# A change to a kernel

A Trainium2 kernel in raw Bass. Each change is traced through the code before it is run; then its result is given, and at the end why.

## The inputs

From the reference program:

~~~python
D_MODEL = 1024
BATCH = 1
SEQ = 512
DEPTH = 1
HEAD_DIM = 64
FOX_HEADS = 8
FOX_W = FOX_HEADS * HEAD_DIM
CONV_WIDTH = 512
CONV_K = 3
NSA_HEADS = 8
NSA_KV_GROUPS = 2
NSA_W = NSA_HEADS * HEAD_DIM
NSA_KV_W = NSA_KV_GROUPS * HEAD_DIM
CMP_LEN = 32
CMP_STRIDE = 16
SEL_LEN = 64
SEL_TOP = 16
WIN = 512
Q_BLOCK = 128
D_FF = 2816
FFN_CONV_K = 3
N_BRANCH = 3
EPS = 1e-6
NEG_INF = -1e30
FORCE_BONUS = 1e4
IN_SIZES = (D_MODEL, D_MODEL, D_MODEL,
            FOX_W, FOX_W, FOX_W, FOX_HEADS,
            CONV_WIDTH, CONV_WIDTH, CONV_WIDTH,
            NSA_W,
            NSA_KV_W, NSA_KV_W,
            NSA_KV_W, NSA_KV_W,
            NSA_KV_W, NSA_KV_W,
            NSA_HEADS * 3)
IN_DIM = sum(IN_SIZES)
FOX_F_OFFSET = 3 * D_MODEL + 3 * FOX_W
kernel_name = 'hybrid_fox_shortconv_nsa_block'
~~~

The reference program's inputs, by name, type and shape:

~~~text
x: float32 [1, 512, 1024]
norm_mix_g: float32 [1, 1024]
w_in: float32 [1, 1024, 7456]
b_in: float32 [1, 7456]
cmp_pe_k: float32 [1, 32, 64]
cmp_w1_k: float32 [1, 2048, 64]
cmp_w2_k: float32 [1, 64, 64]
cmp_pe_v: float32 [1, 32, 64]
cmp_w1_v: float32 [1, 2048, 64]
cmp_w2_v: float32 [1, 64, 64]
sc_conv_w: float32 [1, 3, 512]
w_br_a: float32 [1, 512, 1024]
w_br_b: float32 [1, 512, 1024]
w_br_c: float32 [1, 512, 1024]
w_o: float32 [1, 1024, 1024]
norm_ffn_g: float32 [1, 1024]
w_up: float32 [1, 1024, 5632]
ffn_conv_w: float32 [1, 3, 2816]
w_down: float32 [1, 2816, 1024]
norm_final_g: float32 [1024]
~~~

## The kernel

This version passes the check below. Parts that the changes do not touch are left out, as marked.

~~~python
import concourse.bass as bass
from concourse import mybir
from contextlib import ExitStack
D_MODEL = 1024
SEQ = 512
HEAD_DIM = 64
FOX_HEADS = 8
NSA_HEADS = 8
BR_W = 512
D_FF = 2816
CMP_LEN = 32
CMP_STRIDE = 16
EPS = 1e-6
NEG = -8e30
SCALE = HEAD_DIM ** -0.5
P128 = 128
KT = D_MODEL // P128
QT = SEQ // P128
FT = D_FF // P128
PAIRS = FOX_HEADS // 2
CH = KT * P128
O_GA, O_GB, O_GC = 0, D_MODEL, 2 * D_MODEL
O_FQ = 3 * D_MODEL
O_FK = O_FQ + BR_W
O_FV = O_FK + BR_W
O_FF = O_FV + BR_W
O_CB = O_FF + FOX_HEADS
O_CC = O_CB + BR_W
O_CX = O_CC + BR_W
O_NQ = O_CX + BR_W
O_KC = O_NQ + BR_W
O_VC, O_KS, O_VS, O_KW, O_VW = (O_KC + P128 * n for n in range(1, 6))
O_NG = O_VW + P128
C_GATE = 0
C_FQ, C_FK = 24, 28
C_CB, C_CC, C_CX = 32, 36, 40
C_NQ = 44
C_NK = 48
C_SC = 52
C_GMIX, C_GFFN = 64, 72
C_PEK = 80
N_COLS1 = C_PEK + CMP_LEN
C_FFN = 0
C_PEV = 3 * FT
# ... lines 45 to 49 left out
N_FOX, T_FOX = 7, 7
N_CMP, T_CMP = N_FOX + 6 * PAIRS, T_FOX + 6 * PAIRS
N_NSA, T_NSA = N_CMP + 2, T_CMP + 2
N_MIX, T_MIX = N_NSA + 8 * PAIRS, T_NSA + 10 * PAIRS
N_WO, T_WO = N_MIX + 6, T_MIX + 10
N_UP, T_UP = N_WO + 8, T_WO + 8
N_DN, T_DN = N_UP + 2 * FT, T_UP + 2 * FT
N_END = N_DN + FT - 1
NSA_TILES = (0, 1, 2, 3, 5, 6, 7, 9)
Z_FOX = (1, 1)
Z_CMP = tuple(z + 3 * PAIRS for z in Z_FOX)
Z_NSA = tuple(z + 1 for z in Z_CMP)
Z_MIX = tuple(z + 5 * PAIRS for z in Z_NSA)
Z_WO = tuple(z + 5 for z in Z_MIX)
Z_UP = tuple(z + 4 for z in Z_WO)
MIX_ORDER = (("gc", 6), ("yc", 0), ("yc", 2), ("gc", 7), ("yc", 4), ("yc", 6))
N_BLK = SEQ // CMP_STRIDE
CZ_W = 2 * N_BLK + 2
HALF_R = CMP_STRIDE // 2
P_LEN = [P128 * (i + 1) for i in range(QT)]
P_OFF = [0, 128, 384, 768]
P_ALL = sum(P_LEN)
T_LEN = [SEQ - P128 * j for j in range(QT)]
T_OFF = [0, 512, 1024, 896]
def hybrid_block(nc, x, norm_mix_g, w_in, b_in, cmp_pe_k, cmp_w1_k, cmp_w2_k, cmp_pe_v, cmp_w1_v,
                 cmp_w2_v, sc_conv_w, w_br_a, w_br_b, w_br_c, w_o, norm_ffn_g, w_up, ffn_conv_w,
                 w_down, norm_final_g, out):
    F = mybir.dt.float32
    R = mybir.dt.float32r
    ACT = mybir.ActivationFunctionType
    ALU = mybir.AluOpType
    AX = mybir.AxisListType
    ds = bass.ds
    w_in, b_in = w_in[0], b_in[0]
    w_o, w_up, w_down = w_o[0], w_up[0], w_down[0]
    w_br = [w_br_a[0], w_br_b[0], w_br_c[0]]
    with ExitStack() as ctx:
        def sb(name, shape, dt=F, scope=ctx):
            return scope.enter_context(nc.sbuf_tensor(name, shape, dt))
        def sem(name):
            return ctx.enter_context(nc.semaphore(name))
        raw = sb("raw", [P128, 2, CH])
        w_hi = sb("w_hi", [P128, 2, CH], R)
        w_lo = sb("w_lo", [P128, 2, CH], R)
        with ExitStack() as s:
            y_out = sb("y_out", [P128, QT, D_MODEL], F, s)
            last_raw = sb("last_raw", [P128, D_MODEL], F, s)
            last_hi = sb("last_hi", [P128, D_MODEL], R, s)
            last_lo = sb("last_lo", [P128, D_MODEL], R, s)
        h_hi = sb("h_hi", [P128, KT, SEQ], R)
# ... lines 100 to 105 left out
        stat = sb("stat", [P128, 4, 4])
# ... lines 107 to 117 left out
            x2_t = sb("x2_t", [P128, QT, D_MODEL], F, s)
# ... lines 119 to 190 left out
        x2 = sb("x2", [P128, KT, SEQ], F, ffn)
        with ExitStack() as s:
            x_r = sb("x_r", [P128, QT, D_MODEL], F, s)
        act_hi = sb("act_hi", [P128, FT, SEQ], R, ffn)
        act_lo = sb("act_lo", [P128, FT, SEQ], R, ffn)
# ... lines 196 to 201 left out
        g_out = sb("g_out", [P128, D_MODEL], F, ffn)
        ffn.close()
        S = [ctx.enter_context(nc.psum_tensor(f"s_bank{n}", [P128, SEQ], F)) for n in range(5)]
        O = ctx.enter_context(nc.psum_tensor("o_bank", [P128, SEQ], F))
        Z = [ctx.enter_context(nc.psum_tensor(f"z_bank{n}", [P128, SEQ], F)) for n in range(2)]
        banks = [*S, O, *Z]
        cum_dram = nc.dram_tensor("cum_scratch", [FOX_HEADS, SEQ], F, kind="Internal").ap()
# ... lines 209 to 211 left out
        tile_done = sem("tile_done")
# ... lines 213 to 249 left out
        pv_done = sem("pv_done")
        o_hi_done = sem("o_hi_done"); o_lo_done = sem("o_lo_done")
        o_saved = sem("o_saved"); o_sum = sem("o_sum"); o_mid = sem("o_mid")
        cz_ready = sem("cz_ready"); hid_done = sem("hid_done"); hid_ready = sem("hid_ready"); hid_sum = sem("hid_sum")
        gelu_done = sem("gelu_done")
        cmp_done = sem("cmp_done"); cmp_hi = sem("cmp_hi"); cmp_lo = sem("cmp_lo")
        c_scored = sem("c_scored"); c_step = sem("c_step"); c_exp = sem("c_exp")
        c_ready = sem("c_ready"); c_t = sem("c_t"); c_t_hi = sem("c_t_hi"); c_t_lo = sem("c_t_lo")
        alibi_ready = sem("alibi_ready"); alibi_scaled = sem("alibi_scaled")
        mix_done = sem("mix_done"); gb_used = sem("gb_used")
        mix_hi = sem("mix_hi"); mix_lo = sem("mix_lo")
        xr_loaded = sem("xr_loaded"); xr_t = sem("xr_t"); xr_copied = sem("xr_copied");
        xg_hi = sem("xg_hi"); xg_lo = sem("xg_lo"); sq_done = sem("sq_done"); acc_done = sem("acc_done")
        ss_done = sem("ss_done"); rs_sqrt = sem("rs_sqrt"); rs_ready = sem("rs_ready")
        u_ready = sem("u_ready"); u_w2 = sem("u_w2"); u_step = sem("u_step"); u_silu = sem("u_silu")
        uv_done = sem("uv_done"); act_hi_done = sem("act_hi_done"); act_lo_done = sem("act_lo_done")
        down_done = sem("down_done"); x2_turned = sem("x2_turned"); x2_kept = sem("x2_kept")
        last_loaded = sem("last_loaded"); last_hi_done = sem("last_hi_done"); last_lo_done = sem("last_lo_done")
        y_added = sem("y_added"); y_sqd = sem("y_sqd"); y_ms = sem("y_ms"); y_sqrt = sem("y_sqrt"); y_rs = sem("y_rs")
        g_loaded = sem("g_loaded")
        y_gained = sem("y_gained"); y_low = sem("y_low"); y_high = sem("y_high"); y_stored = sem("y_stored")
        neg_pre = sem("neg_pre")
        c_red = sem("c_red"); c_half = sem("c_half")
        eps_ready = sem("eps_ready")
        N_CONST = 16
        x_bank = [S[4], O, Z[0], S[3], S[0], S[1], S[2], Z[1]]
        v2_bank = x_bank[0:QT]
        def pt_part(tile, b):
            if b < 4:
                return tile[:, b // 2, SEQ * (b % 2):SEQ * (b % 2) + SEQ], S[b][:, :]
            return tile[:, :, 2 * SEQ:P_ALL], S[4][:, :].rearrange("p (a q) -> p a q", a=2)
        block = ctx.enter_context(nc.Block())
        w_k = w_in.rearrange("(k p) n -> p k n", p=P128)
        up_k = w_up.rearrange("(k p) n -> p k n", p=P128)
        wo_k = w_o.rearrange("(k p) n -> p k n", p=P128)
        def load_v2_part(queue, n, logits):
            k0, k1 = V2_K[n]
            to = raw[:, n % 2, 0:V2_W * (k1 - k0)].rearrange("p (k m) -> p k m", m=V2_W)
            if logits:
                cols, done = ((V2_V, O_FF, FOX_HEADS), (V2_V + FOX_HEADS, O_NG, 3 * NSA_HEADS)), lg_loaded[n]
            else:
                cols, done = ((0, O_VS, P128), (P128, O_VW, P128)), raw_loaded[n % 2]
            for c, o, m in cols:
                queue.dma_start(to[:, :, c:c + m], w_k[:, k0:k1, o:o + m]).then_inc(done, 16)
        @block.sync
        def _(sp):
            def view(slot, k):
                return raw[:, slot, :].rearrange("p (k m) -> p k m", k=k)
            def raw_free(n):
                if not isinstance(n, int) or n >= 2:
                    sp.wait_ge(lo_split, n - 1)
            def load8(n, slot, src, col):
                raw_free(n)
                for h in range(2):
                    sp.dma_start(view(slot, KT)[:, 4 * h:4 * h + 4, :],
                                 src[:, 4 * h:4 * h + 4, ds(col, P128)]).then_inc(raw_loaded[slot], 16)
            def load_nq(n, slot, t):
                raw_free(n)
                for g in range(2):
                    sp.dma_start(view(slot, KT)[:, :, 64 * g:64 * g + 64],
                                 w_k[:, :, ds(O_NQ + 256 * g + HEAD_DIM * t, HEAD_DIM)]).then_inc(raw_loaded[slot], 16)
            def load_ab(n, slot, m):
                raw_free(n)
                for b in range(2):
                    sp.dma_start(view(slot, KT)[:, 4 * b:4 * b + 4, :],
                                 w_br[b].rearrange("(k p) n -> p k n", p=P128)[:, :, ds(P128 * m, P128)]) \
                        .then_inc(raw_loaded[slot], 16)
# ... lines 317 to 323 left out
            def load_v2(n, logits):
                load_v2_part(sp, n, logits)
# ... lines 326 to 335 left out
            def load_v(n):
                raw_free(n)
                for kk in range(2):
                    sp.dma_start(view(n % 2, 2)[:, kk, :], w_k[:, 2 * (n - N_V2) + kk, O_FV:O_FF]).then_inc(raw_loaded[n % 2], 16)
# ... lines 340 to 360 left out
            sp.wait_ge(cum_stored, 16)
            def fox_loads(i, last):
                n = N_FOX + 6 * i
                def load_w1(b):
                    for s in range(2):
                        for h in range(2):
                            sp.dma_start(w1[64 * s:64 * s + 64, b, ds(2 * i, 2), h, :],
                                         (cmp_w1_k, cmp_w1_v)[b][0].rearrange("(h s r d) m -> h s d r m", h=2, s=2, d=HEAD_DIM)
                                         [h, s, :, ds(2 * i, 2), :]).then_inc(w1_loaded, 16)
# ... lines 370 to 397 left out
            def load_yc(n, m):
                raw_free(n)
                for g in range(2):
                    sp.dma_start(view(n % 2, 4)[64 * g:64 * g + 64, :, :],
                                 w_br[2].rearrange("(g t d) n -> g d t n", g=2, d=HEAD_DIM)[g, :, :, P128 * m:P128 * (m + 2)]) \
                        .then_inc(raw_loaded[n % 2], 16)
# ... lines 404 to 414 left out
            for m in range(KT):
                load8(n, n % 2, wo_k, P128 * m)
                n += 1
            with sp.Fori(0, FT) as i:
                load8(N_UP + 2 * i, 1, up_k, P128 * i)
                load8(N_UP + 2 * i + 1, 0, up_k, D_FF + P128 * i)
            def load_down(n, slot, j):
                raw_free(n)
                for h in range(2):
                    sp.dma_start(view(slot, 2)[:, h, :], w_down[ds(P128 * j, P128), BR_W * h:BR_W * h + BR_W]) \
                        .then_inc(raw_loaded[slot], 16)
            load_down(N_DN, 1, 0)
            load_down(N_DN + 1, 0, 1)
            sp.wait_ge(tile_done, T_DN)
            sp.dma_start(last_raw[:, :], w_down[P128 * (FT - 1):P128 * FT, :]).then_inc(last_loaded, 16)
            with sp.Fori(1, FT // 2 - 1) as i:
                load_down(N_DN + 2 * i, 1, 2 * i)
                load_down(N_DN + 2 * i + 1, 0, 2 * i + 1)
            load_down(N_END - 1, (N_END - 1) % 2, FT - 2)
            sp.dma_start(g_out[:, :], norm_final_g.rearrange("(a n) -> a n", a=1).to_broadcast([P128, D_MODEL])).then_inc(g_loaded, 16)
            out_v = out[0].rearrange("(t p) n -> p t n", p=P128)
            for t in range(QT):
                for h, done in enumerate((y_low, y_high)):
                    sp.wait_ge(done, t + 1)
                    cols = slice(BR_W * h, BR_W * h + BR_W)
                    sp.dma_start(out_v[:, t, cols], y_out[:, t, cols]).then_inc(y_stored, 16)
            sp.wait_ge(y_stored, 32 * QT)
        @block.gpsimd
        def _(pool):
            def split_lo(slot, n, wide=CH):
                pool.wait_ge(hi_split, n + 1)
                pool.tensor_tensor(w_lo[:, slot, 0:wide], raw[:, slot, 0:wide], w_hi[:, slot, 0:wide].bitcast(F), ALU.subtract) \
                    .then_inc(lo_split, 1)
            pool.memset(rows1[:, HEAD_DIM:P128], 0.0).then_inc(rows_zero, 1)
            pool.memset(rows2[:, HEAD_DIM:P128], 0.0).then_inc(rows_zero, 1)
            pool.memset(ident[:, :], 0.0).then_inc(consts, 1)
            pool.memset(ones[:, :], 1.0).then_inc(consts, 1)
            pool.wait_ge(consts, 1)
            pool.affine_select(out=ident[:, :], in_=ident[:, :], compare_op=ALU.not_equal, fill=1.0,
                               base=0, pattern=[[-1, P128]], channel_multiplier=1).then_inc(consts, 1)
            pool.memset(tri[:, :], 0.0).then_inc(consts, 1)
            pool.memset(f_one[:, :], 1.0).then_inc(consts, 1)
            pool.memset(c_mask[:, :, :, :], 1.0).then_inc(consts, 1)
            pool.iota(c_bias[:, :, :, :], [[-P128, QT], [0, 2], [CMP_STRIDE, CMP_LEN]], base=CMP_LEN - 1,
                      channel_multiplier=-1, allow_small_or_imprecise_dtypes=True).then_inc(consts, 1)
            pool.wait_ge(consts, 7)
            pool.affine_select(out=tri[:, :], in_=tri[:, :], compare_op=ALU.is_ge, fill=NEG,
                               base=0, pattern=[[-1, P128]], channel_multiplier=1).then_inc(consts, 1)
            pool.affine_select(out=c_mask[:, :, :, :], in_=c_mask[:, :, :, :], compare_op=ALU.is_ge, fill=0.0,
                               base=1 - CMP_LEN, pattern=[[P128, QT], [0, 2], [-CMP_STRIDE, CMP_LEN]],
                               channel_multiplier=1).then_inc(consts, 1)
            for a in range(2):
# ... lines 467 to 475 left out
            def split_lo_v2(n):
                split_lo(n % 2, n, V2_W * (V2_K[n][1] - V2_K[n][0]))
# ... lines 478 to 506 left out
            for a in range(2):
                pool.iota(alibi[:, a, :], [[1, SEQ]], base=P128 - SEQ, channel_multiplier=-1,
                          allow_small_or_imprecise_dtypes=True).then_inc(alibi_ready, 1)
            pool.wait_ge(alibi_ready, 2)
            pool.affine_select(out=alibi[:, :, :], in_=alibi[:, :, :], compare_op=ALU.is_ge, fill=64 * NEG,
                               base=SEQ - P128, pattern=[[0, 2], [-1, SEQ]], channel_multiplier=1).then_inc(alibi_ready, 1)
            with pool.Fori(0, (N_END - 1 - N_NSA - 2) // 2) as i:
                split_lo(1, N_NSA + 2 * i + 2)
                split_lo(0, N_NSA + 2 * i + 3)
            pool.wait_ge(last_hi_done, 1)
            pool.tensor_tensor(last_lo[:, :], last_raw[:, :], last_hi[:, :].bitcast(F), ALU.subtract).then_inc(last_lo_done, 1)
            split_lo(1, N_END - 1)
        @block.tensor
        def _(pe):
            def mm3(out, w, r, first, last):
                pe.matmul(out, w[0], r[0], start=first, stop=False)
                pe.matmul(out, w[0], r[1], start=False, stop=False)
                return pe.matmul(out, w[1], r[0], start=False, stop=last)
            def wt(slot, k, k_tiles=KT, m=0):
                wide = CH // k_tiles
                o = k * wide + m
                return w_hi[:, slot, o:o + P128], w_lo[:, slot, o:o + P128]
            def project(slot, z, n, z_count, act=(h_hi, h_lo), ready=None):
                pe.wait_ge(z_free[z], z_count)
                pe.wait_ge(lo_split, n + 1)
                for k in range(KT):
                    if ready:
                        pe.wait_ge(ready, k + 1)
                    mm = mm3(Z[z][:, :], wt(slot, k), (act[0][:, k, :], act[1][:, k, :]), k == 0, k == KT - 1)
                mm.then_inc(tile_done, 1)
            def branch(slot, z, n, z_count, br, k0):
                pe.wait_ge(z_free[z], z_count)
                pe.wait_ge(lo_split, n + 1)
                for k in range(PAIRS):
                    mm = mm3(Z[z][:, :], wt(slot, k0 + k), (br_hi[:, br + k, :], br_lo[:, br + k, :]), k == 0, k == PAIRS - 1)
                mm.then_inc(tile_done, 1)
            def scores(kh, kl, pair, saved=None):
                def qk(tiles, done=scored):
                    for part in range(3):
                        for a, i, place in tiles:
                            rows, toks = slice(64 * a, 64 * a + 64), slice(P128 * i, P128 * i + P128)
                            bank, col = place
                            mm = pe.matmul(S[bank][:, col:col + P_LEN[i]], (q_hi, q_hi, q_lo)[part][rows, toks],
                                           (kh, kl, kh)[part][rows, 0:P_LEN[i]], start=(part == 0), stop=(part == 2))
                            if part == 2 and i != 2:
                                mm.then_inc(done if i == 1 else scored, 1)
                t3 = ((0, 3, (4, 0)), (1, 3, (2, 0)))
                t2 = ((0, 2, (1, 0)), (1, 2, (3, 0)))
# ... lines 555 to 572 left out
            def transposes(pair):
                def pt(a, j, bank, col):
                    for i in range(j, QT):
                        mm = pe.transpose(S[bank][:, col + P128 * (i - j):col + P128 * (i - j + 1)],
                                          p_f[:, a, P_OFF[i] + P128 * j:P_OFF[i] + P128 * (j + 1)], ident[:, :])
                    return mm
# ... lines 579 to 584 left out
                pt(1, 2, 4, T_LEN[2]).then_inc(pt_ready, 1)
            def product(v, pair, first, last):
                for b, tiles in enumerate((((0, 0),), ((0, 1), (0, 3)), ((1, 0),), ((1, 1), (1, 3)), ((0, 2), (1, 2)))):
                    pe.wait_ge(pt_lo_done, 5 * pair + b + 1 + 1)
                    for a, j in tiles:
                        o = T_OFF[j]
                        to = (O, S[0])[a][:, P128 * j:SEQ]
                        pe.matmul(to, v[:, a, j, :], pt_hi[:, a, o:o + T_LEN[j]], start=first[a] and j == 0, stop=False)
                        mm = pe.matmul(to, v[:, a, j, :], pt_lo[:, a, o:o + T_LEN[j]], start=False, stop=last[a] and j == 2)
                return mm
            for done in (pv_done, c_t):
                pe.sem_inc(done, 1)
            def x_tile(k, t):
                return pe.transpose(x_bank[k][:, P128 * t:P128 * t + P128], x_n[:, t, P128 * k:P128 * k + P128], ident[:, :])
# ... lines 599 to 644 left out
            with pe.Fori(0, PAIRS) as i:
# ... lines 646 to 659 left out
                pe.wait_ge(vpad, 4 * i + 4)
                product(vp, i, (True, True), (True, True)).then_inc(pv_done, 1)
            assert N_CMP == N_FOX + 6 * PAIRS and Z_CMP[0] == Z_FOX[0] + 3 * PAIRS
            project((N_CMP + 1) % 2, 1, N_CMP + 1, Z_CMP[1])
# ... lines 664 to 679 left out
            mm.then_inc(cmp_done, 1)
            def nsa_pair(i, first):
                n, z = N_NSA + 8 * i, 5 * i
                z0, z1 = Z_NSA[0] + z, Z_NSA[1] + z
# ... lines 684 to 707 left out
                for a, to in enumerate((O, S[0])):
                    pe.matmul(to[:, :], vc[:, a, :], c_pt[:, :], start=True, stop=False)
                product(vn[:, 0, :, :, :], PAIRS + 2 * i, (False, False), (False, True)).then_inc(pv_s_done, 1)
                scores(nk_hi[:, 3, :], nk_lo[:, 3, :], PAIRS + 2 * i + 1, i + 1)
                project(0, 0, n + 5, z0 + 3)
# ... lines 713 to 715 left out
                project(0, 1, n + 7, z1 + 4)
                product(vn[:, 1, :, :, :], PAIRS + 2 * i + 1, (False, True), (True, True)).then_inc(pv_done, 1)
            nsa_pair(0, True)
            with pe.Fori(1, PAIRS) as i:
# ... lines 720 to 737 left out
            for m in range(KT):
# ... lines 739 to 743 left out
                project((N_WO + m) % 2, m % 2, N_WO + m, Z_WO[m % 2] + m // 2, (br_hi, br_lo),
                        None if m else mix_lo)
            project(1, 0, N_UP, Z_UP[0], ready=xg_lo)
            pe.wait_ge(acc_done, KT)
            pe.matmul(S[4][:, :], ones[:, :], x_acc[:, :], start=True, stop=True).then_inc(ss_done, 1)
            def turn_x2(h):
                for t in range(QT):
                    for m in range(4):
                        mm = pe.transpose(S[t][:, P128 * m:P128 * m + P128], x2[:, 4 * h + m, P128 * t:P128 * t + P128], ident[:, :])
                    mm.then_inc(x2_turned, 1)
            pe.wait_ge(xr_copied, KT)
            turn_x2(0)
            project(0, 1, N_UP + 1, Z_UP[1])
            pe.wait_ge(x2_kept, QT)
            turn_x2(1)
            with pe.Fori(1, FT) as i:
                project(1, 0, N_UP + 2 * i, Z_UP[0] + i)
                project(0, 1, N_UP + 2 * i + 1, Z_UP[1] + i)
            def down(j, t, h, whi, wlo, first, last):
                toks, cols = slice(P128 * t, P128 * t + P128), slice(BR_W * h, BR_W * h + BR_W)
                return mm3(banks[2 * t + h][:, :], (act_hi[:, j, toks], act_lo[:, j, toks]), (whi[:, cols], wlo[:, cols]), first, last)
            pe.wait_ge(x2_kept, 2 * QT)
            for j in range(FT - 2):
                n = N_DN + j
                pe.wait_ge(lo_split, n + 1)
                pe.wait_ge(act_lo_done, j + 1 + 1)
                for t in range(QT):
                    for h in range(2):
                        if j == 0 and t == QT - 1:
                            pe.wait_ge(z_free[h], Z_UP[h] + FT)
                        mm = down(j, t, h, w_hi[:, n % 2, :], w_lo[:, n % 2, :], j == 0, False)
                mm.then_inc(tile_done, 1)
            n = N_END - 1
            pe.wait_ge(lo_split, n + 1)
            pe.wait_ge(last_lo_done, 1)
            pe.wait_ge(act_lo_done, FT + 1)
            for t in range(QT):
                for h in range(2):
                    down(FT - 2, t, h, w_hi[:, n % 2, :], w_lo[:, n % 2, :], False, False)
                    down(FT - 1, t, h, last_hi, last_lo, False, True).then_inc(down_done, 1)
        @block.scalar
        def _(act):
            def split_hi(slot, n, tiles):
                act.wait_ge(raw_loaded[slot], 32 * (n // 2) + 32)
                wide = CH
                if n < N_V2:
                    act.wait_ge(lg_loaded[n], 32)
                    wide = V2_W * (V2_K[n][1] - V2_K[n][0])
                if tiles:
                    act.wait_ge(tile_done, tiles)
                act.activation(w_hi[:, slot, 0:wide], raw[:, slot, 0:wide], ACT.Copy).then_inc(hi_split, 1)
            def split_hi_in_loop(slot, loads, tiles):
                act.wait_ge(raw_loaded[slot], 32 * loads)
                act.wait_ge(tile_done, tiles)
                act.activation(w_hi[:, slot, :], raw[:, slot, :], ACT.Copy).then_inc(hi_split, 1)
            def evac_hi(dst, src, done, bias=0.0):
                act.activation(dst, src, ACT.Identity, bias=bias).then_inc(done, 1)
            def exponentials(pair, a):
                act.wait_ge(neg_ready, pair + 1)
                for i in range(QT):
                    t = p_f[:, a, P_OFF[i]:P_OFF[i] + P_LEN[i]]
                    act.activation(t, t, ACT.Exp, bias=neg_mx[:, a, i:i + 1], accum_out=p_sum[:, a, i:i + 1]).then_inc(exp_done, 1)
            def pt_high(pair):
                for b in range(5):
                    act.wait_ge(pt_ready, 5 * pair + b + 1)
                    dst, src = pt_part(pt_hi, b)
                    act.activation(dst, src, ACT.Copy).then_inc(pt_hi_done, 1)
# ... lines 811 to 814 left out
            for t in range(QT):
                act.wait_ge(x_loaded[t], 16)
                act.activation(x_n[:, t, :], x_in[:, t, :], ACT.Square, accum_out=stat[:, 0, t:t + 1]).then_inc(x_ss, 1)
                act.wait_ge(x_ss, t + 1)
                act.activation(stat[:, 2, t:t + 1], stat[:, 0, t:t + 1], ACT.Sqrt, bias=eps_c[:, :], scale=1.0 / D_MODEL).then_inc(x_sqrt, 1)
            split_hi(0, 0, 0)
            act.wait_ge(cols_ready, 2)
            for k in range(KT):
                act.wait_ge(x_t, k + 1)
                act.activation(h_hi[:, k, :], x_bank[k][:, :], ACT.Copy, scale=cols1[:, C_GMIX + k:C_GMIX + k + 1]).then_inc(h_hi_done, 1)
                if k == 4:
                    split_hi(1, 1, 0)
# ... lines 827 to 836 left out
            act.activation(fg[:, :], Z[1][0:FOX_HEADS, :], ACT.Copy).then_inc(z_free[1], 1)
            act.activation(lg_t[:, :, FOX_HEADS:], lg_t[:, :, FOX_HEADS:], ACT.Tanh, scale=0.5).then_inc(ng_tanh, 1)
            split_hi(1, 5, 4)
            act.wait_ge(fe_step, 1)
            act.activation(fe[:, :], fe[:, :], ACT.Exp).then_inc(fe_step, 1)
            act.wait_ge(fe_step, 2)
            act.activation(fe[:, :], fe[:, :], ACT.Ln, bias=1.0).then_inc(fe_step, 1)
            split_hi(0, 6, 5)
            split_hi(1, 7, 6)
# ... lines 846 to 850 left out
            def gate_c(m, z, tiles):
                act.wait_ge(tile_done, tiles)
                act.activation(g_c[:, m, :], Z[z][:, :], ACT.Tanh, bias=half_b[:, 16 + m:17 + m], scale=0.5).then_inc(z_free[z], 1)
            def fox_q(i):
                act.wait_ge(tile_done, T_FOX + 6 * i + 1)
                evac_hi(q_hi[:, :], Z[0][:, :], q_hi_done, cols1[:, ds(C_FQ + i, 1)])
                split_hi_in_loop(1, 3 * i + 5, T_FOX + 6 * i + 1)
            def fox_pair(i, last):
                T, L = T_FOX + 6 * i, 3 * i
# ... lines 860 to 863 left out
                act.wait_ge(tile_done, T + 3)
                act.activation(conv_b[:, :], Z[0][:, :], ACT.Identity, bias=cols1[:, ds(C_CB + i, 1)]).then_inc(z_free[0], 1)
                split_hi_in_loop(1, L + 6, T + 3)
                exponentials(i, 0)
                split_hi_in_loop(0, L + 7, T + 4)
                act.wait_ge(tile_done, T + 4)
                act.wait_ge(conv_lo, i + 1)
                act.activation(conv_c[:, :], Z[1][:, :], ACT.Identity, bias=cols1[:, ds(C_CC + i, 1)]).then_inc(z_free[1], 1)
                exponentials(i, 1)
                split_hi_in_loop(1, L + 7, T + 5)
                act.wait_ge(conv_t_done, i + 1)
                act.activation(conv_u[:, :], conv_t[:, 2:SEQ + 2], ACT.Copy, scale=cols1[:, ds(C_SC + 8 + i, 1)]).then_inc(conv_w2, 1)
                act.wait_ge(tile_done, T + 6)
                evac_hi(nk_hi[:, i, :], Z[1][:, :], nk_hi_done, cols1[:, ds(C_NK + i, 1)])
# ... lines 878 to 888 left out
                for a, acc in enumerate((O, S[0])):
                    rows = slice(64 * a, 64 * a + 64)
                    act.activation(br_hi[rows, i, :], acc[rows, :], ACT.Copy).then_inc(o_hi_done, 1)
            fox_q(0)
            with act.Fori(0, PAIRS - 1) as i:
# ... lines 894 to 898 left out
            for b, dst in enumerate(([(hid_k[:, :], slice(0, 2 * N_BLK))],
# ... lines 900 to 902 left out
                for d, cols in dst:
                    act.activation(d, hid_t[:, b, cols], ACT.Gelu_apprx_tanh, bias=hid_b[:, b:b + 1]).then_inc(gelu_done, 1)
            act.activation(act_cell[:, 2:3], eps_c[:, :], ACT.Exp)
            def nsa_q(i):
                T, L = T_NSA + 10 * i, 4 * i + N_NSA // 2
                act.wait_ge(tile_done, T + 1)
                evac_hi(q_hi[:, :], Z[0][:, :], q_hi_done, cols1[:, ds(C_NQ + i, 1)])
                split_hi_in_loop(1, L + 2, T + 1)
# ... lines 911 to 914 left out
            for a in range(2):
                cols = slice(64 * a, 64 * a + 64)
                act.activation(vc[:, a, cols], O[:, cols], ACT.Copy).then_inc(cmp_hi, 1)
            def nsa_pair(i, first):
                T, L = T_NSA + 10 * i, 4 * i + N_NSA // 2
# ... lines 920 to 923 left out
                def tanh_gate(dst, z, col):
                    act.activation(dst, Z[z][:, :], ACT.Tanh, bias=half_b[:, col], scale=0.5).then_inc(z_free[z], 1)
                act.wait_ge(z_free[1], z1 - 1)
                act.wait_ge(tile_done, T + 2)
# ... lines 928 to 964 left out
            def mix_high(m):
                act.wait_ge(mix_done, m + 1)
                act.activation(br_hi[:, m, :], mix[:, m, :], ACT.Copy, scale=0.5).then_inc(mix_hi, 1)
            n, tau = N_MIX, 0
            pending = []
# ... lines 970 to 983 left out
            for m in range(KT):
                split_hi((N_WO + m + 1) % 2, N_WO + m + 1, T_WO + m)
                act.wait_ge(xr_t, m + 1)
                act.activation(x2[:, m, :], S[m % 4][:, :], ACT.Copy).then_inc(xr_copied, 1)
                act.wait_ge(z_free[m % 2], Z_WO[m % 2] + m // 2 + 1)
                act.activation(h_hi[:, m, :], x2[:, m, :], ACT.Copy, scale=cols1[:, C_GFFN + m:C_GFFN + m + 1]).then_inc(xg_hi, 1)
            split_hi((N_UP + 1) % 2, N_UP + 1, T_UP)
            act.wait_ge(ss_done, 1)
            act.activation(rstd[:, :], S[4][:, :], ACT.Sqrt, bias=eps_c[:, :], scale=1.0 / D_MODEL).then_inc(rs_sqrt, 1)
            def keep_x2(h):
                for t in range(QT):
                    act.wait_ge(x2_turned, QT * h + t + 1)
                    act.activation(x2_t[:, t, BR_W * h:BR_W * h + BR_W], S[t][:, :], ACT.Copy).then_inc(x2_kept, 1)
            keep_x2(0)
            act.activation(act_cell[:, 3:4], eps_c[:, :], ACT.Silu)
            def up_pair(i):
                T, L = T_UP + 2 * i, i + N_UP // 2
                split_hi_in_loop(1, L + 2, T + 1)
                act.wait_ge(u_ready, i + 1)
                act.wait_ge(act_lo_done, i + 1)
                act.activation(u_c[:, :], u_t[:, 2:SEQ + 2], ACT.Copy, scale=cols2[:, ds(C_FFN + 2 * FT + i, 1)]).then_inc(u_w2, 1)
                act.wait_ge(u_step, 2 * i + 2 + 1)
                act.activation(u_c[:, :], u_c[:, :], ACT.Silu).then_inc(u_silu, 1)
                split_hi_in_loop(0, L + 3, T + 2)
                act.wait_ge(uv_done, i + 1)
                act.activation(act_hi[:, i, :], u_c[:, :], ACT.Copy).then_inc(act_hi_done, 1)
            up_pair(0)
            keep_x2(1)
            with act.Fori(1, FT) as i:
                up_pair(i)
            T, L = T_DN, N_DN // 2
            with act.Fori(0, FT // 2 - 2) as i:
                split_hi_in_loop(1, L + i + 2, T + 2 * i + 1)
                split_hi_in_loop(0, L + i + 3, T + 2 * i + 2)
            act.wait_ge(last_loaded, 16)
            act.activation(last_hi[:, :], last_raw[:, :], ACT.Copy).then_inc(last_hi_done, 1)
            split_hi(1, N_END - 1, T_DN + FT - 3)
            act.activation(act_cell[:, 4:5], eps_c[:, :], ACT.Sqrt)
            def square(t, h):
                act.wait_ge(y_added, 2 * t + h + 1)
                act.activation(x2[:, 2 * t + h, :], y_out[:, t, BR_W * h:BR_W * h + BR_W], ACT.Square, accum_out=stat[:, h, t:t + 1]).then_inc(y_sqd, 1)
            def root(t):
                act.wait_ge(y_ms, t + 1)
                act.wait_ge(y_sqd, 2 * t + 2)
                act.activation(stat[:, 3, t:t + 1], stat[:, 1, t:t + 1], ACT.Sqrt, bias=stat[:, 2, t:t + 1], scale=1.0 / D_MODEL).then_inc(y_sqrt, 1)
            def scale_low(t):
                act.wait_ge(y_gained, t + 1)
                act.wait_ge(y_rs, t + 1)
                act.activation(y_out[:, t, 0:BR_W], y_out[:, t, 0:BR_W], ACT.Copy, scale=stat[:, 3, t:t + 1]).then_inc(y_low, 1)
            for t in range(QT):
                square(t, 0)
                if t:
                    scale_low(t - 1)
                square(t, 1)
                root(t)
            scale_low(QT - 1)
        @block.vector
        def _(dve):
            def sub_lo(dst, src, bias, hi, done):
                dve.scalar_tensor_tensor(dst, src, bias, hi.bitcast(F), ALU.add, ALU.subtract).then_inc(done, 1)
            def pt_low(pair):
                for b in range(5):
                    dve.wait_ge(pt_hi_done, 5 * pair + b + 1)
                    if b == 0:
                        dve.wait_ge(pt_ready, 5 * pair + 5)
                    dst, src = pt_part(pt_lo, b)
                    hi, _ = pt_part(pt_hi, b)
                    dve.tensor_tensor(dst, src, hi.bitcast(F), ALU.subtract).then_inc(pt_lo_done, 1)
            score_at = {(0, 3): (4, 0, 1), (1, 3): (2, 0, 2), (0, 2): (1, 0, 3), (0, 0): (1, P_LEN[2], 3),
                        (1, 2): (3, 0, 4), (1, 0): (3, P_LEN[2], 4), (0, 1): (0, 0, 5), (1, 1): (0, P_LEN[1], 5)}
            def mask_tile(a, i, k0, k1, bias, top):
                bank, col, _ = score_at[a, i]
                return dve.tensor_tensor_reduce(p_f[:, a, P_OFF[i] + k0:P_OFF[i] + k1], S[bank][:, col + k0:col + k1],
                                                bias, SCALE, -3e38, ALU.add, ALU.max, top)
            def wait_scores(pair, a, i):
                n = score_at[a, i][2]
                if (a, i) in ((0, 3), (0, 2), (1, 3), (1, 2), (0, 1)):
                    dve.wait_ge(scored, 5 * pair + n)
                    dve.memset(wait_cell[:, n - 1:n], 0.0)
            def invert(pair, a):
                dve.wait_ge(exp_done, 8 * pair + 4 * a + 4)
                dve.reciprocal(p_inv[:, a, :], p_sum[:, a, :]).then_inc(inv_ready, 1)
            def normalise(a):
                for i in range(QT):
                    t = p_f[:, a, P_OFF[i]:P_OFF[i] + P_LEN[i]]
                    op = dve.tensor_scalar(t, t, p_inv[:, a, i:i + 1], None, ALU.mult)
                op.then_inc(normed, 1)
# ... lines 1071 to 1073 left out
            for t in range(QT):
                dve.wait_ge(x_sqrt, t + 1)
                dve.reciprocal(stat[:, 3, t:t + 1], stat[:, 2, t:t + 1]).then_inc(x_rs, 1)
                dve.wait_ge(x_rs, t + 1)
                parts = 2 if t == QT - 1 else 1
                for p in range(parts):
                    cols = slice(D_MODEL // parts * p, D_MODEL // parts * (p + 1))
                    dve.tensor_scalar(x_n[:, t, cols], x_in[:, t, cols], stat[:, 3, t:t + 1], None, ALU.mult).then_inc(x_normed, 1)
            dve.wait_ge(cols_t, 1)
            dve.tensor_copy(cols1[:, :], Z[1][:, 0:N_COLS1]).then_inc(cols_ready, 1)
# ... lines 1084 to 1092 left out
            for t in (3, 0, 1, 2):
                dve.tensor_tensor(lg_t[:, t, :], v2_bank[t][:, V2_V:V2_W], vb[:, BR_W + V2_V:BR_W + V2_W], ALU.add).then_inc(lg_ready, 1)
                dve.tensor_tensor(v2_f[:, t, :, :].rearrange("p b d -> p (b d)"), v2_bank[t][:, 0:V2_V], vb[:, BR_W:BR_W + V2_V], ALU.add) \
                    .then_inc(z_free[0] if t == 2 else v2_ready, 1)
            dve.wait_ge(z_free[1], 1)
            dve.scalar_tensor_tensor(fe[:, :], fg[:, :], -1.0, fg[:, :], ALU.mult, ALU.min).then_inc(fe_step, 1)
            dve.wait_ge(v2_ready, 3)
            dve.wait_ge(z_free[0], 1)
# ... lines 1101 to 1108 left out
            dve.wait_ge(fe_step, 3)
            dve.scalar_tensor_tensor(fe[:, :], fg[:, :], 0.0, fe[:, :], ALU.min, ALU.subtract).then_inc(fe_step, 1)
            dve.wait_ge(consts, 5)
            dve.wait_ge(fe_step, 4)
# ... lines 1113 to 1116 left out
            for t in range(QT):
                dve.tensor_tensor(v_f[:, t, :], S[t][:, :], vb[:, 0:BR_W], ALU.add).then_inc(vf_ready, 1)
            for t in range(QT):
                dve.wait_ge(vf_hi, t + 1)
                dve.tensor_tensor(fv_lo[:, t, :], v_f[:, t, :], fv_hi[:, t, :].bitcast(F), ALU.subtract).then_inc(vf_lo, 1)
            def fox_q_lo(i):
                dve.wait_ge(q_hi_done, i + 1)
                sub_lo(q_lo[:, :], Z[0][:, :], cols1[:, ds(C_FQ + i, 1)], q_hi[:, :], z_free[0])
            def fox_pair(i, last):
                T = T_FOX + 6 * i
# ... lines 1127 to 1169 left out
                for a, (acc, rows, others) in enumerate(halves):
                    dve.wait_ge(o_hi_done, 2 * i + a + 1)
                    dve.tensor_tensor(br_lo[rows, i, :], acc[rows, :], br_hi[rows, i, :].bitcast(F), ALU.subtract).then_inc(o_mid, 1)
                for a, (acc, rows, others) in enumerate(halves):
                    dve.wait_ge(o_mid, 2 * i + a + 1)
                    op = dve.tensor_tensor(br_lo[rows, i, :], acc[others, :], br_lo[rows, i, :].bitcast(F), ALU.add)
                op.then_inc(o_lo_done, 1)
            def group_rows(b, pe_col, pe_cols):
                for s in range(2):
                    to = slice(64 * s, 64 * s + 64)
                    for g in range(2):
                        rows = slice(64 * g, 64 * g + 64)
                        hi, lo = (t[rows, b, :].bitcast(F).rearrange("p (c s r) -> p s r c", s=2, r=HALF_R)[:, s, :, :] for t in (nk_hi, nk_lo))
                        dve.tensor_tensor(cz[to, b, :, N_BLK * g:N_BLK * g + N_BLK], hi, lo, ALU.add).then_inc(cz_ready, 1)
                    dve.tensor_copy(cz[to, b, :, 2 * N_BLK:CZ_W],
                                    pe_cols[0:64, pe_col:pe_col + CMP_LEN].rearrange("p (h s r) -> p s r h", h=2, s=2)[:, s, :, :]) \
                        .then_inc(cz_ready, 1)
# ... lines 1187 to 1202 left out
            for a in range(2):
                cols, others = slice(64 * a, 64 * a + 64), slice(64 - 64 * a, P128 - 64 * a)
                dve.wait_ge(cmp_hi, 3)
                dve.tensor_tensor(vc[:, a, others], O[:, cols], vc[:, a, cols].bitcast(F), ALU.subtract).then_inc(cmp_lo, 1)
            dve.wait_ge(alibi_scaled, 2)
            with dve.Fori(0, PAIRS) as i:
                T = T_NSA + 10 * i
                z0, z1 = Z_NSA[0] + 5 * i, Z_NSA[1] + 5 * i
                def softmax_scores(pair):
                    for a, t in score_at:
                        wait_scores(pair, a, t)
                        op = mask_tile(a, t, 0, P_LEN[t], alibi[:, a, SEQ - P_LEN[t]:SEQ], mx[:, a, t:t + 1])
                    op.then_inc(masked, 1)
                    dve.wait_ge(masked, pair + 1 + 1)
                    dve.tensor_scalar(neg_mx[:, :, :], mx[:, :, :], -1.0, None, ALU.mult).then_inc(neg_ready, 1)
                def gated_norm(pair, br):
                    for a in range(2):
                        invert(pair, a)
                        dve.wait_ge(inv_ready, 4 * pair - 2 * PAIRS + 2 * a + 1)
                        g = gates[:, br, 4 * a:4 * a + 4, :][:, ds(i, 1), :].rearrange("p h t -> p (h t)")
                        dve.tensor_tensor(p_inv[:, a, :], p_inv[:, a, :], g, ALU.mult).then_inc(inv_ready, 1)
                        dve.wait_ge(inv_ready, 4 * pair - 2 * PAIRS + 2 * a + 2)
                        normalise(a)
# ... lines 1226 to 1258 left out
                def gated(m, t, z_a, z_b):
                    dve.wait_ge(z_free[1], z_a)
                    dve.wait_ge(tile_done, t + 1)
                    dve.scalar_tensor_tensor(mix[:, m, :], g_a[:, :], 1.0, Z[1][:, :], ALU.add, ALU.mult).then_inc(z_free[1], 1)
                    dve.wait_ge(z_free[0], z_b)
                    dve.wait_ge(tile_done, t + 2)
                    dve.scalar_tensor_tensor(g_b[:, :], g_b[:, :], 1.0, Z[0][:, :], ALU.add, ALU.mult).then_inc(z_free[0], 1)
                    dve.wait_ge(z_free[1], z_a + 1)
                    dve.wait_ge(z_free[0], z_b + 1)
                    dve.tensor_tensor(mix[:, m, :], mix[:, m, :], g_b[:, :], ALU.add).then_inc(gb_used, 1)
# ... lines 1269 to 1314 left out
            for m in range(KT):
                z = m % 2
                dve.wait_ge(xr_copied, m + 1)
                dve.wait_ge(tile_done, T_WO + m + 1)
                dve.tensor_tensor(x2[:, m, :], Z[z][:, :], x2[:, m, :], ALU.add).then_inc(z_free[z], 1)
                dve.wait_ge(z_free[z], Z_WO[z] + m // 2 + 1)
                dve.wait_ge(xg_hi, m + 1)
# ... lines 1322 to 1325 left out
                sq = x_sq if m else x_acc
                dve.tensor_tensor(sq[:, :], x2[:, m, :], x2[:, m, :], ALU.mult).then_inc(sq_done if m else acc_done, 1)
                if m:
                    dve.wait_ge(sq_done, m)
# ... lines 1330 to 1334 left out
            with dve.Fori(0, FT) as i:
                T = T_UP + 2 * i
                dve.wait_ge(u_step, 2 * i + 1)
                dve.wait_ge(tile_done, T + 1)
                dve.tensor_tensor(u_t[:, 2:SEQ + 2], Z[0][:, :], rstd[:, :], ALU.mult).then_inc(z_free[0], 1)
                dve.wait_ge(z_free[0], Z_UP[0] + i + 1)
                dve.memset(u_t[:, 0:2], 0.0).then_inc(u_ready, 1)
                dve.wait_ge(u_w2, i + 1)
                for tap in (1, 0):
                    dve.scalar_tensor_tensor(u_c[:, :], u_t[:, tap:SEQ + tap], cols2[:, ds(C_FFN + FT * tap + i, 1)], u_c[:, :],
                                             ALU.mult, ALU.add).then_inc(u_step, 1)
                    dve.wait_ge(u_step, 2 * i + 2 - tap + 1)
                dve.wait_ge(tile_done, T + 2)
                dve.tensor_tensor(v_t[:, :], Z[1][:, :], rstd[:, :], ALU.mult).then_inc(z_free[1], 1)
                dve.wait_ge(z_free[1], Z_UP[1] + i + 1)
                dve.wait_ge(u_silu, i + 1)
                dve.tensor_tensor(u_c[:, :], u_c[:, :], v_t[:, :], ALU.mult).then_inc(uv_done, 1)
                dve.wait_ge(act_hi_done, i + 1)
                dve.tensor_tensor(act_lo[:, i, :], u_c[:, :], act_hi[:, i, :].bitcast(F), ALU.subtract).then_inc(act_lo_done, 1)
            def add_residual(t, h):
                cols = slice(BR_W * h, BR_W * h + BR_W)
                dve.wait_ge(down_done, 2 * t + h + 1)
                dve.tensor_tensor(y_out[:, t, cols], banks[2 * t + h][:, :], x2_t[:, t, cols], ALU.add).then_inc(y_added, 1)
            def gain_low(t):
                dve.wait_ge(y_sqd, 2 * t + 1)
                dve.tensor_scalar(stat[:, 2, t:t + 1], stat[:, 0, t:t + 1], 1.0 / D_MODEL, EPS, ALU.mult, ALU.add).then_inc(y_ms, 1)
                dve.tensor_tensor(y_out[:, t, 0:BR_W], y_out[:, t, 0:BR_W], g_out[:, 0:BR_W], ALU.mult).then_inc(y_gained, 1)
            def scale_high(t):
                dve.wait_ge(y_sqrt, t + 1)
                dve.reciprocal(stat[:, 3, t:t + 1], stat[:, 3, t:t + 1]).then_inc(y_rs, 1)
                dve.wait_ge(y_rs, t + 1)
                dve.scalar_tensor_tensor(y_out[:, t, BR_W:D_MODEL], y_out[:, t, BR_W:D_MODEL], stat[:, 3, t:t + 1], g_out[:, BR_W:D_MODEL],
                                         ALU.mult, ALU.mult).then_inc(y_high, 1)
            dve.wait_ge(g_loaded, 16)
            for t in range(QT):
                add_residual(t, 0)
                if t:
                    scale_high(t - 1)
                add_residual(t, 1)
                gain_low(t)
            scale_high(QT - 1)
_INS = ["x", "norm_mix_g", "w_in", "b_in", "cmp_pe_k", "cmp_w1_k", "cmp_w2_k", "cmp_pe_v", "cmp_w1_v",
        "cmp_w2_v", "sc_conv_w", "w_br_a", "w_br_b", "w_br_c", "w_o", "norm_ffn_g", "w_up", "ffn_conv_w",
        "w_down", "norm_final_g"]
def kernel(**inputs):
    import numpy as np
    import concourse.bacc as bacc
    from concourse import mybir
    from concourse.bass_utils import run_bass_kernel_spmd
    nc = bacc.Bacc("TRN2", target_bir_lowering=False, num_devices=1, dynamic_dma_scratch_size=1024)
    arrays, args = {}, []
    for name in _INS:
        a = np.ascontiguousarray(inputs[name])
        arrays[f"in_{name}"] = a
        args.append(nc.dram_tensor(f"in_{name}", a.shape, mybir.dt.from_np(a.dtype), kind="ExternalInput").ap())
    out = nc.dram_tensor("out_0", (1, SEQ, D_MODEL), mybir.dt.float32, kind="ExternalOutput").ap()
    hybrid_block(nc, *args, out)
    r = run_bass_kernel_spmd(nc, [arrays], core_ids=[0])
    return r.results[0]["out_0"]
~~~

## The check

Each version is built for the chip and then run in the instruction-level simulator with its race detector on. The run must end, and the outputs must be finite and agree with the reference within bounds. A version can fail by a data race, a semaphore race, a deadlock, NaN or inf, wrong values, a read of memory that it has not written, or a refusal by the build. The simulator fills memory that was never written with NaN and refuses most reads of bytes that still belong to an earlier tile. The race detector takes semaphore waits and drains, with what follows from them, as order. Queue order serves between TensorE's matmuls and transposes, except in the row-tile case below; on another engine it does not order a compute instruction's write after an earlier compute instruction's read, whatever the distance. It also counts as data races, when nothing orders them, two engines on one PSUM bank and 32-partition quadrant, reads included; two matmuls from different row tiles of one tiling mode into one bank and quadrant; and two Pool instructions in which different Q7 cores both read or both write the same 16 partitions, the cores being counted from each operand's start partition. A wait on an engine's compute instruction covers its earlier compute instructions. Most reads of SBUF or PSUM bytes last written under another tensor's name are refused, padding included.

## Change 1, to the kernel above

~~~diff
--- before.py
+++ after.py
@@ -69,6 +69,7 @@
 P_LEN = [P128 * (i + 1) for i in range(QT)]
 P_OFF = [0, 128, 384, 768]
 P_ALL = sum(P_LEN)
+LAST_COLS = ((0, 512), (512, 768), (768, 1024))
 T_LEN = [SEQ - P128 * j for j in range(QT)]
 T_OFF = [0, 512, 1024, 896]
 def hybrid_block(nc, x, norm_mix_g, w_in, b_in, cmp_pe_k, cmp_w1_k, cmp_w2_k, cmp_pe_v, cmp_w1_v,
@@ -433,12 +434,16 @@
             load_down(N_END - 1, (N_END - 1) % 2, FT - 2)
             sp.dma_start(g_out[:, :], norm_final_g.rearrange("(a n) -> a n", a=1).to_broadcast([P128, D_MODEL])).then_inc(g_loaded, 16)
             out_v = out[0].rearrange("(t p) n -> p t n", p=P128)
-            for t in range(QT):
+            for t in range(QT - 1):
                 for h, done in enumerate((y_low, y_high)):
                     sp.wait_ge(done, t + 1)
                     cols = slice(BR_W * h, BR_W * h + BR_W)
                     sp.dma_start(out_v[:, t, cols], y_out[:, t, cols]).then_inc(y_stored, 16)
-            sp.wait_ge(y_stored, 32 * QT)
+            for q in (1, 2):
+                sp.wait_ge(y_high, QT - 1 + q)
+                cols = slice(*LAST_COLS[q])
+                sp.dma_start(out_v[:, QT - 1, cols], y_out[:, QT - 1, cols]).then_inc(y_stored, 16)
+            sp.wait_ge(y_stored, 32 * QT + 16)
         @block.gpsimd
         def _(pool):
             def split_lo(slot, n, wide=CH):
@@ -759,9 +764,9 @@
             with pe.Fori(1, FT) as i:
                 project(1, 0, N_UP + 2 * i, Z_UP[0] + i)
                 project(0, 1, N_UP + 2 * i + 1, Z_UP[1] + i)
-            def down(j, t, h, whi, wlo, first, last):
-                toks, cols = slice(P128 * t, P128 * t + P128), slice(BR_W * h, BR_W * h + BR_W)
-                return mm3(banks[2 * t + h][:, :], (act_hi[:, j, toks], act_lo[:, j, toks]), (whi[:, cols], wlo[:, cols]), first, last)
+            def down(j, t, h, whi, wlo, first, last, c0=0, c1=BR_W):
+                toks, cols = slice(P128 * t, P128 * t + P128), slice(BR_W * h + c0, BR_W * h + c1)
+                return mm3(banks[2 * t + h][:, c0:c1], (act_hi[:, j, toks], act_lo[:, j, toks]), (whi[:, cols], wlo[:, cols]), first, last)
             pe.wait_ge(x2_kept, 2 * QT)
             for j in range(FT - 2):
                 n = N_DN + j
@@ -777,10 +782,14 @@
             pe.wait_ge(lo_split, n + 1)
             pe.wait_ge(last_lo_done, 1)
             pe.wait_ge(act_lo_done, FT + 1)
-            for t in range(QT):
-                for h in range(2):
-                    down(FT - 2, t, h, w_hi[:, n % 2, :], w_lo[:, n % 2, :], False, False)
-                    down(FT - 1, t, h, last_hi, last_lo, False, True).then_inc(down_done, 1)
+            def finish(t, h, c0, c1):
+                down(FT - 2, t, h, w_hi[:, n % 2, :], w_lo[:, n % 2, :], False, False, c0, c1)
+                down(FT - 1, t, h, last_hi, last_lo, False, c1 == BR_W, c0, c1).then_inc(down_done, 1)
+            for t in range(QT - 1):
+                finish(t, 0, 0, BR_W)
+                finish(t, 1, 0, BR_W)
+            for c0, c1 in LAST_COLS:
+                finish(QT - 1, c0 // BR_W, c0 % BR_W, c0 % BR_W + c1 - c0)
         @block.scalar
         def _(act):
             def split_hi(slot, n, tiles):
@@ -1021,11 +1030,14 @@
             act.activation(act_cell[:, 4:5], eps_c[:, :], ACT.Sqrt)
             def square(t, h):
                 act.wait_ge(y_added, 2 * t + h + 1)
-                act.activation(x2[:, 2 * t + h, :], y_out[:, t, BR_W * h:BR_W * h + BR_W], ACT.Square, accum_out=stat[:, h, t:t + 1]).then_inc(y_sqd, 1)
-            def root(t):
-                act.wait_ge(y_ms, t + 1)
-                act.wait_ge(y_sqd, 2 * t + 2)
-                act.activation(stat[:, 3, t:t + 1], stat[:, 1, t:t + 1], ACT.Sqrt, bias=stat[:, 2, t:t + 1], scale=1.0 / D_MODEL).then_inc(y_sqrt, 1)
+                c0, c1 = LAST_COLS[h] if t == QT - 1 else (BR_W * h, BR_W * h + BR_W)
+                ss = stat[:, h, t:t + 1] if h < 2 else stat[:, 1, 0:1]
+                act.activation(x2[:, 2 * t + min(h, 1), 0:c1 - c0], y_out[:, t, c0:c1], ACT.Square, accum_out=ss).then_inc(y_sqd, 1)
+                return ss
+            def root(t, ss, count, sums):
+                act.wait_ge(y_ms, sums)
+                act.wait_ge(y_sqd, count)
+                act.activation(stat[:, 3, t:t + 1], ss, ACT.Sqrt, bias=stat[:, 2, t:t + 1], scale=1.0 / D_MODEL).then_inc(y_sqrt, 1)
             def scale_low(t):
                 act.wait_ge(y_gained, t + 1)
                 act.wait_ge(y_rs, t + 1)
@@ -1034,9 +1046,15 @@
                 square(t, 0)
                 if t:
                     scale_low(t - 1)
-                square(t, 1)
-                root(t)
+                ss = square(t, 1)
+                if t == QT - 1:
+                    ss = square(t, 2)
+                    root(t, ss, 2 * t + 3, t + 2)
+                else:
+                    root(t, ss, 2 * t + 2, t + 1)
             scale_low(QT - 1)
+            act.wait_ge(y_low, QT)
+            act.dma_start(out[0].rearrange("(t p) n -> p t n", p=P128)[:, QT - 1, 0:BR_W], y_out[:, QT - 1, 0:BR_W]).then_inc(y_stored, 16)
         @block.vector
         def _(dve):
             def sub_lo(dst, src, bias, hi, done):
@@ -1352,25 +1370,36 @@
                 dve.wait_ge(act_hi_done, i + 1)
                 dve.tensor_tensor(act_lo[:, i, :], u_c[:, :], act_hi[:, i, :].bitcast(F), ALU.subtract).then_inc(act_lo_done, 1)
             def add_residual(t, h):
-                cols = slice(BR_W * h, BR_W * h + BR_W)
+                c0, c1 = LAST_COLS[h] if t == QT - 1 else (BR_W * h, BR_W * h + BR_W)
+                acc = banks[2 * t + c0 // BR_W][:, c0 % BR_W:c0 % BR_W + c1 - c0]
                 dve.wait_ge(down_done, 2 * t + h + 1)
-                dve.tensor_tensor(y_out[:, t, cols], banks[2 * t + h][:, :], x2_t[:, t, cols], ALU.add).then_inc(y_added, 1)
+                dve.tensor_tensor(y_out[:, t, c0:c1], acc, x2_t[:, t, c0:c1], ALU.add).then_inc(y_added, 1)
+            def add_square(t):
+                dve.wait_ge(y_sqd, 2 * t + 2)
+                dve.wait_ge(y_ms, t + 1)
+                dve.scalar_tensor_tensor(stat[:, 2, t:t + 1], stat[:, 1, t:t + 1], 1.0 / D_MODEL, stat[:, 2, t:t + 1], ALU.mult, ALU.add) \
+                    .then_inc(y_ms, 1)
             def gain_low(t):
                 dve.wait_ge(y_sqd, 2 * t + 1)
                 dve.tensor_scalar(stat[:, 2, t:t + 1], stat[:, 0, t:t + 1], 1.0 / D_MODEL, EPS, ALU.mult, ALU.add).then_inc(y_ms, 1)
+                if t == QT - 1:
+                    add_square(t)
                 dve.tensor_tensor(y_out[:, t, 0:BR_W], y_out[:, t, 0:BR_W], g_out[:, 0:BR_W], ALU.mult).then_inc(y_gained, 1)
             def scale_high(t):
                 dve.wait_ge(y_sqrt, t + 1)
                 dve.reciprocal(stat[:, 3, t:t + 1], stat[:, 3, t:t + 1]).then_inc(y_rs, 1)
                 dve.wait_ge(y_rs, t + 1)
-                dve.scalar_tensor_tensor(y_out[:, t, BR_W:D_MODEL], y_out[:, t, BR_W:D_MODEL], stat[:, 3, t:t + 1], g_out[:, BR_W:D_MODEL],
-                                         ALU.mult, ALU.mult).then_inc(y_high, 1)
+                for c0, c1 in LAST_COLS[1:] if t == QT - 1 else ((BR_W, D_MODEL),):
+                    dve.scalar_tensor_tensor(y_out[:, t, c0:c1], y_out[:, t, c0:c1], stat[:, 3, t:t + 1], g_out[:, c0:c1],
+                                             ALU.mult, ALU.mult).then_inc(y_high, 1)
             dve.wait_ge(g_loaded, 16)
             for t in range(QT):
                 add_residual(t, 0)
                 if t:
                     scale_high(t - 1)
                 add_residual(t, 1)
+                if t == QT - 1:
+                    add_residual(t, 2)
                 gain_low(t)
             scale_high(QT - 1)
 _INS = ["x", "norm_mix_g", "w_in", "b_in", "cmp_pe_k", "cmp_w1_k", "cmp_w2_k", "cmp_pe_v", "cmp_w1_v",
~~~

### Trace

1. The diff, hunk by hunk.
 - `LAST_COLS`: new constant of three column ranges, (0,512), (512,768), (768,1024).
 - sync: six stores for t=0..2, then two stores for t=3 gated by `y_high`, and a final wait on `y_stored`.
 - tensor: `down` gains `c0, c1`. `finish` replaces the last loop, with three pieces for t=3. Touches PSUM `banks[6]`, `banks[7]` and `down_done`.
 - scalar: `square`, `root` and the tail. Touches `x2`, `stat`, `y_sqd`, `y_sqrt`, and one new store on the ACT queue.
 - vector: `add_residual`, new `add_square`, `gain_low`, `scale_high`, and a third `add_residual` at t=3.

2. Store counts. The sync queue issues 3×2 + 2 = 8 stores and ACT issues 1, so 9×16 = 144. The wait is `32 * QT + 16` = 128 + 16 = 144, the full sum, so no subset of the stores can meet it. `y_high` gets 1 each at t=0,1,2 and two at t=3, total 5. The sync waits are `QT - 1 + q` = 4 and 5. `y_low` reaches 4 and ACT waits 4 before its DMA. These agree.

3. `down` slicing. `LAST_COLS` calls: (0,512) gives `finish(3, 0, 0, 512)`; (512,768) gives `finish(3, 1, 0, 256)`; (768,1024) gives `finish(3, 1, 256, 512)`. The weight columns are 512h+c0 to 512h+c1: 0:512, 512:768, 768:1024. The outputs are `banks[2 * t + h][:, c0:c1]`: bank 6 whole, bank 7 columns 0:256, bank 7 columns 256:512. With `banks = [*S, O, *Z]`, bank 6 is `Z[0]` and bank 7 is `Z[1]`. Values are right: start is False throughout, so accumulation continues from the j=0 start over the whole bank, and no bits are cleared.
 The `stop` flag is `c1 == BR_W`, hence False for bank 7's first half. The Trainium skill (PSUM) states that `last_mm` has no observable effect on hardware, so the data is unaffected. How the simulator treats a read before the stop mark is not settled here.

4. `down_done` count. t=0..2 give 6 increments. The three t=3 pieces give 7, 8, 9. `add_residual(3, h)` waits `2 * t + h + 1` = 7, 8, 9. The pairing is one to one, and one engine increments it in program order.

5. Does anything keep VectorE off bank 7 while TensorE still writes there? In `add_residual(3, 1)`, c0=512 and c1=768, so `acc = banks[6 + 1][:, 0:256]`, that is `Z[1][:, 0:256]` on all 128 partitions, after `dve.wait_ge(down_done, 8)`. Value 8 comes from the last matmul of `finish(3, 1, 0, 256)`. TensorE then goes straight on with `finish(3, 1, 256, 512)`, six matmuls into `Z[1][:, 256:512]` on all 128 partitions. Between the two `finish` calls there is only `.then_inc(down_done, 1)`; no `pe.wait_ge` on `y_added` or anything else stands in that loop. On the VectorE side the wait is for 8, not 9.
 So the VectorE read of `Z[1]` and the six TensorE writes into `Z[1]` have no order in either direction. The columns are disjoint, but the bank and all four quadrants are the same. The Trainium skill (PSUM) says that two engines in the same bank and quadrant collide whether or not the bytes overlap, and asks for guarding by bank and quadrant. The check counts exactly that pair as a data race. In the version before, bank 7 was read only after its single increment 8, which followed all writes to it; the split removed that.

6. Bank 6 for comparison. `add_residual(3, 0)` reads `Z[0]` after 7, and all later matmuls go to `Z[1]`. Those are different banks. `add_residual(3, 2)` reads `Z[1][:, 256:512]` after 9, when nothing on TensorE follows. Only the middle piece is exposed.

7. `stat` use. `square(3, 2)` accumulates into `stat[:, 1, 0:1]`, the cell of `square(0, 1)`. The earlier reader is `root(0)` on ACT. Is the reuse ordered? `root(0)` increments `y_sqrt` to 1; VectorE's `scale_high(0)` waits for it and raises `y_rs`; ACT's `scale_low(0)` waits `y_rs` 1, long before `square(3, 2)`. The write is ordered after the read. `stat[:, h, t:t + 1]` is used for h<2 only.

8. Sum of squares at t=3. `gain_low(3)` waits `y_sqd` 7 and writes `stat[:, 2, 3]` = s0/1024 + EPS, making `y_ms` 4. `add_square(3)` waits `y_sqd` 8 and `y_ms` 4, adds s1/1024 and makes `y_ms` 5. `root(3, ss, 9, 5)` waits both, then takes sqrt(s2/1024 + `stat[:, 2, 3]`). All three parts are counted once. `y_sqd` reaches 6 + 3 = 9 and `y_added` reaches 9; `square(3, 2)` waits 9. No cycle: VectorE issues `add_residual(3, 2)` before `gain_low(3)`, and ACT's `scale_low(2)` needs `y_rs` 3 from `scale_high(2)`, issued before `add_residual(3, 1)`.

9. `x2` scratch. `square(3, 1)` writes `x2[:, 7, 0:256]`, and `square(3, 2)` has `2 * t + min(h, 1)` = 7 and writes the same 256 columns. No ACT wait on `y_sqd` 8 stands between. ACT waits `y_added` 9, which VectorE raises without waiting for `square(3, 1)`. These are two writes of one engine to one place with only queue order between; the Trainium skill calls ScalarE strict FIFO for its queue, which is an issue order. Whether the detector flags this pair stays open, and the bytes are never read. At most it would be the same class as step 5.

10. `y_out` at t=3. `scale_high(3)` splits columns 512:768 and 768:1024 after `y_rs` 4, which follows `y_sqrt` 4, which follows `y_sqd` 9, so the squares have finished reading. Each store follows its own `y_high` value. `scale_low(3)` waits `y_gained` 4 and `y_rs` 4, and the ACT store waits `y_low` 4. These close.

11. Weighing. Counts, values, indices and the stat reuse hold, and no wait is unmeetable. The VectorE read of `Z[1][:, 0:256]` against TensorE's writes of `Z[1][:, 256:512]` is unordered on every schedule, so the detector is expected to report it as a PSUM bank conflict. Step 9 would be the same letter. The open point of the stop flag ranks below. The forecast is a data race.

Verdict before the run: it fails with a data race (chance of passing: 4 in 100).

### Result

The version failed with a data race.

~~~text
PsumBankConflict: PSUM bank conflict (core 0): DVE READ(z_bank1) and the earlier PE WRITE(z_bank1) both use PSUM bank 7, partitions 0-31, and nothing orders them: the earlier instruction is PE instruction #4409 and engine DVE is only synchronized with PE instructions through #4403.
Prior Instruction I-3330 :  PE Matmult out=[dt.float32@z_bank1_set+256:[[512, 128], [1, 256]]] in=[dt.float32r@last_hi_set+768:[[1024, 128], [1, 256]], dt.float32r@act_lo_set+11136:[[11264, 128], [1, 128]]] start_tensor_calc=False stop_tensor_calc=True tile_size=(128, 128) tile_position=(0, 0)  update:S[down_done]++1
Current Instruction I-5228 : DVE TensorTensor wait:S[down_done]>=8 out=[dt.float32@y_out_set+3584:[[4096, 128], [1, 256]]] in=[dt.float32@z_bank1_set:[[512, 128], [1, 256]], dt.float32@x2_t_set+3584:[[4096, 128], [1, 256]]] op=AluOpType.add  update:S[y_added]++1
~~~

## Trying a fix

Step 5: I-5228 waits `down_done` 8, covering PE through #4403; I-3330, #4409, is the sixth later matmul in bank 7. The middle `add_residual` must wait 9; PE needs no change. Step 9's scratch overlap is mended by giving `square(3, 2)` its own columns.

~~~diff
--- before.py
+++ after.py
@@ -1033,5 +1033,6 @@
                 c0, c1 = LAST_COLS[h] if t == QT - 1 else (BR_W * h, BR_W * h + BR_W)
                 ss = stat[:, h, t:t + 1] if h < 2 else stat[:, 1, 0:1]
-                act.activation(x2[:, 2 * t + min(h, 1), 0:c1 - c0], y_out[:, t, c0:c1], ACT.Square, accum_out=ss).then_inc(y_sqd, 1)
+                o = c0 % BR_W
+                act.activation(x2[:, 2 * t + min(h, 1), o:o + c1 - c0], y_out[:, t, c0:c1], ACT.Square, accum_out=ss).then_inc(y_sqd, 1)
                 return ss
             def root(t, ss, count, sums):
@@ -1373,5 +1374,5 @@
                 c0, c1 = LAST_COLS[h] if t == QT - 1 else (BR_W * h, BR_W * h + BR_W)
                 acc = banks[2 * t + c0 // BR_W][:, c0 % BR_W:c0 % BR_W + c1 - c0]
-                dve.wait_ge(down_done, 2 * t + h + 1)
+                dve.wait_ge(down_done, 2 * t + (3 if t == QT - 1 and h else h + 1))
                 dve.tensor_tensor(y_out[:, t, c0:c1], acc, x2_t[:, t, c0:c1], ALU.add).then_inc(y_added, 1)
             def add_square(t):
~~~

At t=3 both bank 7 reads now wait for 9, the last increment of `down_done`, so every TensorE write there precedes them. TensorE waits for nothing on VectorE in that tail, so no cycle arises. The two squares write columns 0:256 and 256:512 of `x2[:, 7]`, inside the row. The adds, squares, scalings and stores stay split. The remaining risk is a second fault around the reused `stat` cell or the new store; step 7 and step 10 order both. Chance of passing: 90 in 100.

The patched version passed the check.

The pass confirms step 5's fault: waiting for 9 puts bank 7's last write before both reads, a cure, though not run on a chip. It gives up the overlap of the middle add with TensorE's last piece. "must wait 9" is too strong: the last piece could go to a drained bank and be added separately. The `x2` hunk was not tested alone, so step 9's doubt is unproven.

## Why change 1 failed

The check and the Trainium skill's PSUM page decide it: two engines need an order between them on one bank and quadrant, even at disjoint columns. Before the change, each bank's single `down_done` increment came after its last matmul.

A chip is exposed as well: the page measured `PSUM_COLLISION` and mostly wrong read data for overlapping accesses, and TensorE starts the next piece at once. No chip run is shown.

The trace in hindsight. Step 5 decided it. Steps 2, 4 and 8 hold in their counts: 9 stores give 144, `down_done` and `y_added` reach 9, and `root(3, ...)` waits for 9 and 5.

Of step 3's stop flag, the patched version shows this much: every `down` matmul on bank 7's columns 0:256 has `stop` False, and reading them passes once the flagged matmul on 256:512 is done. A read before that flag was not run cleanly.

Step 9's double write of `x2[:, 7, 0:256]` stays open: the patched version sends the two squares to 0:256 and 256:512, so its pass does not judge the old pair. The stat reuse of step 7 remains there and passes.

To carry over. When an accumulator is split by columns so that one part can be read early, check whether the later part is still being written to the same PSUM bank and quadrant by TensorE. A semaphore count that covers only the read columns does not order that pair.
